# A change to a kernel

A Trainium2 kernel in Tile for eight cores. Each change is traced through the code before it is run; then its result is given, and at the end why.

## The inputs

From the reference program:

~~~python
D_MODEL = 1024
BATCH = 1
SEQ = 512
DEPTH = 2
GRID_W = 64
CTX_LEN = 256
ALPHA = (2 * DEPTH) ** 0.25
BETA = (8 * DEPTH) ** -0.25
LN_EPS = 1e-6
D_FF = ((math.ceil(8 * D_MODEL / 3) + 255) // 256) * 256
RWKV_HEAD = 64
D_A = 3 * D_MODEL // 4
H_A = D_A // RWKV_HEAD
DECAY_LORA = 64
ICL_LORA = 64
GATE_LORA = 128
GN_EPS = 64e-5
D_B = D_MODEL - D_A
POOL_WINDOWS = (2, 4, 8, 16)
POOL_GROUP = D_B // len(POOL_WINDOWS)
C_RW = 3 * D_A + 2 * DECAY_LORA + 2 * ICL_LORA + GATE_LORA
D_IN_EVEN = C_RW + D_B
NA_HEAD = 64
H_C = D_MODEL // NA_HEAD
NA_KH = 8
NA_KW = 16
N_EVEN = (DEPTH + 1) // 2
N_ODD = DEPTH // 2
kernel_name = 'rwkv7_pool_natten_hybrid_dit'
~~~

The reference program's inputs, by name, type and shape, before any split over the cores:

~~~text
x: bfloat16 [1, 512, 1024]
c: bfloat16 [1, 1024]
ctx: bfloat16 [1, 256, 1024]
c_ctx: bfloat16 [1024]
ada_w: bfloat16 [2, 1024, 6144]
ada_b: bfloat16 [2, 6144]
ln_g: bfloat16 [2, 2, 1024]
ln_b: bfloat16 [2, 2, 1024]
ffn_w1: bfloat16 [2, 1024, 2816]
ffn_w3: bfloat16 [2, 1024, 2816]
ffn_w2: bfloat16 [2, 2816, 1024]
ev_w_in: bfloat16 [1, 1024, 2944]
ev_shift_mu: bfloat16 [1, 2, 2688]
ev_w0: bfloat16 [1, 2, 768]
ev_w2: bfloat16 [1, 2, 64, 768]
ev_a0: bfloat16 [1, 2, 768]
ev_a2: bfloat16 [1, 2, 64, 768]
ev_g2: bfloat16 [1, 128, 768]
ev_k_k: bfloat16 [1, 768]
ev_k_a: bfloat16 [1, 768]
ev_r_k: bfloat16 [1, 12, 64]
ev_lnx_g: bfloat16 [1, 768]
ev_lnx_b: bfloat16 [1, 768]
ev_pool_w: bfloat16 [1, 4, 64, 64]
ev_pool_scale: bfloat16 [1, 256]
ev_w_out: bfloat16 [1, 1024, 1024]
od_w_in: bfloat16 [1, 1024, 3072]
od_rpb: bfloat16 [1, 16, 15, 31]
od_w_out: bfloat16 [1, 1024, 1024]
~~~

## The kernel

This version passes the check below. Parts that the changes do not touch are left out, as marked.

~~~python
import math
import numpy as np
import ml_dtypes
import concourse.bass as bass
from concourse.expressions import smin
from concourse import mybir
from concourse.kernels.custom_comms.mesh import tile_mesh_allgather_device, tile_mesh_alltoall_device
BF = mybir.dt.bfloat16
F32 = mybir.dt.float32
ALU = mybir.AluOpType
ACT = mybir.ActivationFunctionType
AX = mybir.AxisListType
RG = [list(range(8))]
D = 1024
DFF = 2816
NF = DFF // 128
ALPHA = 4 ** 0.25
LN_EPS = 1e-6
GN_EPS = 64e-5
CDEC = math.exp(-0.5)
NT = 768
NPA = 8
NPB = 6
NPC = 2
W = 800
LAT0 = 8
CTX0 = 536
WINDOWS = (2, 4, 8, 16)
DBG = []
def input_shard_spec():
    return {"ada_w": (None, None, ("core_a", "core_b", "hbm"))}
def _consts():
# ... lines 33 to 51 left out
    for cb, k0 in enumerate((0, 8, 24, 32)):
        c = 16 * cb + cc
        st = np.clip(c - 8, 0, 48)
        kc = k0 + np.arange(32)
        ok = (kc[None] >= st[:, None]) & (kc[None] < st[:, None] + 16)
        msk[:, cb] = np.where(ok, 0.0, -1e30)[:, None, :]
    cb16 = np.concatenate([ident, ones, blk, i64, ind2, masks.reshape(128, 640)], 1).astype(bf)
    cb2 = msk.reshape(128, 1024).astype(bf)
    pool = np.zeros((8, 128, 4, 96), np.float32)
    for R in range(8):
        for g, w in enumerate(WINDOWS):
            for base, n, T, woff, ooff in ((64 * R, 64, 512, 0, 0), (32 * R, 32, 256, 80, 64)):
                for i in range(n):
# ... lines 65 to 68 left out
                    pool[R, woff + i + 8, g, ooff + i] -= 1.0
    return cb16, pool.reshape(8 * 128, 384).astype(bf), cb2
def kernel(tc, ins, outs):
    nc = tc.nc
# ... lines 73 to 78 left out
    V = nc.vector
    S = nc.scalar
    G = nc.gpsimd
    PE = nc.tensor
    pid = nc.partition_id()
    hp = smin(pid, 5)
    def dbg(name, ap):
        if name in DBG:
            shp = list(ap.shape)
            t = nc.dram_tensor(name, shp, ap.dtype)
            nc.sync.dma_start(out=t[tuple(slice(None) for _ in shp)], in_=ap)
    def tables():
        tc.keep_in_program_order(S.preload_act_table_set("natural_log_exp_and_others"))
    def mm(o, l, r, start, stop, skip=False):
        PE.matmul(o, l, r, start=start, stop=stop, skip_group_check=skip)
    def warm(ps, tag, rhs, n, bufs=None):
        cols = rhs.shape[-1]
        j = ps.tile([128, 512], F32, name="junk", tag=tag, **({"bufs": bufs} if bufs else {}))
        for _ in range(n):
            mm(j[:, 0:cols], ident, rhs, True, True)
    def gather_pieces(pieces):
        with tc.collective(replica_groups=RG, shared_outs=[o for o, _ in pieces], sems=len(pieces)) as cc:
            for sem, (o, i) in zip(cc.sems, pieces):
                cc.remote_dma_broadcast_einops(o, i, remote_sem=sem, repeat="R p f -> S p R f")
            for sem, (o, i) in zip(cc.sems, pieces):
                cc.wait_inc(sem, 16, acquire=[o])
# ... lines 105 to 108 left out
    cb16 = cpool.tile([128, NB16], BF, name="cb16")
    epsc = cpool.tile([128, 2], F32, name="epsc")
    V.memset(epsc[:, 0:1], LN_EPS)
    V.memset(epsc[:, 1:2], GN_EPS)
    ident = cb16[:, 0:128]
    ones = cb16[:, 128:256]
    blk = cb16[:, 256:384]
    i64b = cb16[:, 384:448]
    ind2 = cb16[:, 448:450]
    masks = cb16[:, 450:1090].rearrange("p (d c) -> p d c", d=2)
    chain = []
    hold = []
    def gate(ins, dep, why="pace"):
        tc.add_manual_dep(ins.ins, dep.ins.name, mybir.DependencyInfo(mybir.DependencyClass.Sync, mybir.DependencyReason.DATA), reason=why)
    def bulk(out, in_):
        i = nc.sync.dma_start(out=out, in_=in_)
        while hold:
            gate(i, *hold.pop())
        if len(chain) >= 3:
            gate(i, chain[-3])
        chain.append(i)
        return i
    vecT = cpool.tile([128, 3, 128], BF, name="vecT")
    modb = cpool.tile([128, 2, 48], F32, name="modb")
    mod0 = cpool.tile([128, 48, 2], F32, name="mod0")
    mod1 = cpool.tile([128, 48, 2], F32, name="mod1")
    lnT = cpool.tile([128, 64], F32, name="lnT")
    pvec = cpool.tile([128, 24], F32, name="pvec")
    ctxw = cpool.tile([128, 24], F32, name="ctxw")
    poolsc = cpool.tile([128, 2], F32, name="poolsc")
    silu_c = cpool.tile([128, 8, 2], BF, name="silu_c")
# ... lines 140 to 143 left out
    hT = pH.tile([128, 8, W], BF, name="hT")
    xo = cpool.tile([128, 8, 96], BF, name="xo")
    wcols = pH.tile([128, 8, 1024], BF, name="wcols")
    aT = cpool.tile([128, 8, 96], BF, name="aT")
    def vrow(dst, src):
        nc.sync.dma_start(out=dst, in_=src)
    def srow(dst, src):
        S.dma_start(out=dst, in_=src)
# ... lines 152 to 155 left out
    rows = e1.tile([128, 3, 128], BF, name="rows")
    crow = e1.tile([16, 128], BF, name="crow")
    adaw = e1.tile([128, 8, 768], BF, name="adaw0")
    xtok = e1.tile([128, 6, 1024], BF, name="xtok")
    wsrc = ins["ev_w_in"][0].rearrange("(k p) f -> p k f", p=128)
    vrow(crow[0:8, :], ins["c"][0].rearrange("(k p) -> k p", p=128))
    vrow(crow[8:16, :], ins["c_ctx"].rearrange("(k p) -> k p", p=128))
    vrow(cb16[:, 0:128], cb16_d[:, 0:128])
    vrow(xtok[:, 0:4, :], ins["x"][0].rearrange("(j p) f -> p j f", p=128))
    vrow(xtok[:, 4:6, :], ins["ctx"][0].rearrange("(j p) f -> p j f", p=128))
# ... lines 166 to 180 left out
    vrow(rows[96:98, 0, :], ins["ev_pool_scale"][0].rearrange("(k p) -> k p", p=128))
    vrow(cb16[:, 128:], cb16_d[:, 128:])
    late = []
    def wcol(i, b0, n, dyn):
        c0 = bass.ds(hp * 128 + b0, 128) if dyn else slice(b0, b0 + n)
        late.append(nc.sync.dma_start(out=wcols[:, :, i * 128:i * 128 + n], in_=wsrc[:, :, c0]))
    wcol(1, 768, 128, True)
    wcol(3, 2304, 384, False)
    wcol(0, 0, 128, True)
    wcol(2, 1536, 128, True)
    wcol(6, 2688, 256, False)
    ms0 = tc.manual_schedule(engines={mybir.EngineType.PE, mybir.EngineType.Activation, mybir.EngineType.DVE})
    ms0.__enter__()
    tp0 = pe.tile([128, 1024], BF, name="tp0", tag="tp", bufs=2)
    PE.transpose(tp0[:, 0:16], crow[:], ident[0:16, 0:16])
    cth = e1.tile([128, 16], F32, name="cth")
    cf = e1.tile([128, 16], F32, name="cf")
# ... lines 198 to 202 left out
    xT = e1.tile([128, 8, NT], BF, name="xT")
    for k in range(8):
        tp = pe.tile([128, 1024], BF, name="tpx", tag="tp", bufs=2)
# ... lines 206 to 211 left out
    def mods(adaw_t, mps, dst_mine, dst_all, dst, layer, copy=V.tensor_copy):
        for t in range(6):
            for k in range(8):
                mm(mps[:, 2 * t:2 * t + 2], adaw_t(t)[:, k, :], silu_c[:, k, :], k == 0, k == 7)
        sent = copy(dst_mine[:].rearrange("p t c -> p (t c)"), mps)
        tile_mesh_allgather_device(tc, dst_all[:], dst_mine[:].rearrange("p t c -> p (t c)"), "R p f -> S p R f", replica_groups=RG)
        def finish():
            V.tensor_tensor(out=dst[:], in0=dst_all[:].rearrange("p r (t c) -> p (r t) c", c=2),
                            in1=modb[:, layer, :].unsqueeze(2).broadcast_to([128, 48, 2]), op=ALU.add)
            for o in (8, 32):
                V.tensor_scalar(out=dst[:, o:o + 8, :], in0=dst[:, o:o + 8, :], scalar1=1.0, scalar2=None, op0=ALU.add)
        return sent, finish
    mine0 = cpool.tile([128, 6, 2], F32, name="mine0")
    all0 = cpool.tile([128, 8, 12], F32, name="all0")
    mine1 = cpool.tile([128, 6, 2], F32, name="mine1")
    all1 = cpool.tile([128, 8, 12], F32, name="all1")
    mps0 = pe.tile([128, 12], F32, name="mps0", tag="mps")
    sent0, fin0 = mods(lambda t: adaw[:, :, t * 128:(t + 1) * 128], mps0[:], mine0, all0, mod0, 0)
    tpr = pe.tile([128, 1024], BF, name="tpr", tag="tp", bufs=2)
# ... lines 231 to 241 left out
    mu = cpool.tile([128, 6, 3], F32, name="mu")
# ... lines 243 to 247 left out
    omka = cpool.tile([128, 1], F32, name="omka")
    V.tensor_scalar(out=omka[:], in0=pvec[:, 11:12], scalar1=-1.0, scalar2=1.0, op0=ALU.mult, op1=ALU.add)
    warm(pe, "junk", cb16[:, 0:512], 7, 1)
    for i in late[1:]:
        gate(i, sent0, "behind the modulation gather")
# ... lines 253 to 262 left out
    hpool = pH.tile([128, 8, 128], BF, name="hpool")
# ... lines 264 to 267 left out
    dgs = pH.tile([128, 6, 3, 128], BF, name="dgs")
# ... lines 269 to 271 left out
    blkrk = cpool.tile([128, 128], BF, name="blkrk")
    V.tensor_scalar(out=blkrk[:], in0=blk, scalar1=pvec[:, 12:13], scalar2=None, op0=ALU.mult)
    onesd = cpool.tile([128, 128], BF, name="onesd")
    V.tensor_scalar(out=onesd[:], in0=ones, scalar1=1.0 / D, scalar2=None, op0=ALU.mult)
    blk64 = cpool.tile([128, 128], BF, name="blk64")
    V.tensor_scalar(out=blk64[:], in0=blk, scalar1=1.0 / 64, scalar2=None, op0=ALU.mult)
    ms0.__exit__(None, None, None)
    w2l = pH.tile([128, 128], BF, name="w2l")
    a2l = pH.tile([128, 128], BF, name="a2l")
    g2s = pH.tile([128, 768], BF, name="g2s")
    poolw = pH.tile([128, 2, 128], BF, name="poolw")
    poolm = pH.tile([128, 4, 96], BF, name="poolm")
# ... lines 284 to 297 left out
    def load_square(src):
        res = []
        for b in range(2):
            t = wpool.tile([128, 4, 1024], BF, name="wch", tag="wch")
            for o in (0, 2):
                bulk(t[:, o:o + 2, :], src.rearrange("(f p) c -> p f c", p=128)[:, 4 * b + o:4 * b + o + 2, :])
            res.append(t)
        return res
    def ffn_pieces(layer):
# ... lines 307 to 311 left out
        def load(pool, count):
            for _ in range(count):
                s, f0, n = todo.pop(0)
                if s is s2:
                    t = pool.tile([128, 4, 1024], BF, name="wch", tag="wch")
                    for o in range(0, n, 2):
                        bulk(t[:, o:o + 2, :], s2[:, f0 + o:f0 + o + 2, :])
                    w2t.append(t)
                else:
                    t = pool.tile([128, 8, 512], BF, name="wch", tag="wch")
                    for o in range(0, 8, 4):
                        bulk(t[:, o:o + 4, 0:n * 128], s[:, o:o + 4, f0 * 128:(f0 + n) * 128])
                    if s is s1:
                        w13.append([t])
                    else:
                        w13[-1].append(t)
        return load, (w13, w2t)
    adaw1 = []
    for b in range(2):
        t = wpool.tile([128, 8, 512], BF, name="wch", tag="wch")
        i = bulk(t[:, :, 0:384], ins["ada_w"][1].rearrange("(k p) f -> p k f", p=128)[:, :, b * 384:(b + 1) * 384])
        gate(i, sent0, "behind the modulation gather")
        adaw1.append(t)
    T1t = wpool.tile([128, 8, 512], BF, name="wch", tag="wch")
    T1 = T1t[:].rearrange("p a b -> p (a b)")[0:16, 0:1440].rearrange("p (h r m) -> p h r m", h=2, r=15)
# ... lines 337 to 341 left out
    btt = wpool.tile([128, 8, 512], BF, name="wch", tag="wch")
# ... lines 343 to 345 left out
    biasT = cpool.tile([128, 2, 4, 256], BF, name="biasT")
# ... lines 347 to 350 left out
    def bias_part(cb):
        V.tensor_tensor(out=biasT[:, :, cb, :], in0=btmp[:, :, (0, 1, 1, 2)[cb]].rearrange("p h i k -> p h (i k)"), in1=amask[:, cb].unsqueeze(1).broadcast_to([128, 2, 256]), op=ALU.add)
# ... lines 353 to 355 left out
    def ln_consts(pL, li, n, gmod, gm, nxt, last=False):
        nt = 2 if n > 64 else 1
        lg = lnT[:, 8 * li:8 * li + 8].unsqueeze(2).broadcast_to([128, 8, nt])
        lb = lnT[:, 32 + 8 * li:40 + 8 * li].unsqueeze(2).broadcast_to([128, 8, nt])
        small = pL.tile([128, 4, 8, 2], F32, name="lnS%d" % li)
        if last:
            G.tensor_copy(small[:, 0, :, 0:nt], lg)
            G.tensor_copy(small[:, 1, :, 0:nt], lb)
        else:
            mt, msc, msh = nxt
            sc_, sh_ = mt[:, 8 * msc:8 * msc + 8, 0:nt], mt[:, 8 * msh:8 * msh + 8, 0:nt]
            G.tensor_tensor(out=small[:, 0, :, 0:nt], in0=sc_, in1=lg, op=ALU.mult)
            G.tensor_tensor(out=small[:, 1, :, 0:nt], in0=sc_, in1=lb, op=ALU.mult)
            G.tensor_tensor(out=small[:, 1, :, 0:nt], in0=small[:, 1, :, 0:nt], in1=sh_, op=ALU.add)
            G.tensor_scalar(out=small[:, 2, :, 0:nt], in0=lg, scalar1=ALPHA, scalar2=None, op0=ALU.mult)
            G.tensor_scalar(out=small[:, 3, :, 0:nt], in0=lb, scalar1=ALPHA, scalar2=None, op0=ALU.mult)
        res = []
        for r, src in enumerate([gmod[:, 8 * gm:8 * gm + 8, :]] + [small[:, i] for i in range(2 if last else 4)]):
            t = pL.tile([128, 8, n], BF if r else F32, name="lnE%d_%d" % (li, r), tag="lnE%d" % r, bufs=1)
            G.tensor_copy(t[:, :, 0:64], src[:, :, 0:1].broadcast_to([128, 8, 64]))
            if n > 64:
                G.tensor_copy(t[:, :, 64:96], src[:, :, 1:2].broadcast_to([128, 8, 32]))
            res.append(t)
        return res
    ps2_c = tc.psum_pool(name="psP1", bufs=1)
# ... lines 381 to 383 left out
    m01t = pt2.tile([128, 2, NT], BF, name="m01t")
# ... lines 385 to 388 left out
    mhalf = cpool.tile([128, 12], F32, name="mhalf")
    V.memset(mhalf[:], -0.5)
    pbuf = [pt2.tile([128, 772], BF, name="pbuf%d" % i) for i in range(3)]
# ... lines 392 to 395 left out
    rT = p2.tile([128, NT], BF, name="rT")
    kT = pt2.tile([128, NT], BF, name="kT")
    vT = p2.tile([128, NT], BF, name="vT")
    kraw = pt2.tile([128, NT], BF, name="kraw")
    sq = pt2.tile([128, NT], BF, name="sq")
    gT = cpool.tile([128, 6, 96], BF, name="gT")
    AR = [p2.tile([128, 2, NT], BF, name="AR%d" % d) for d in range(2)]
    Bh = [p2.tile([128, NT], BF, name="Bh%d" % d) for d in range(2)]
    Kh = [p2.tile([128, NT], BF, name="Kh%d" % d) for d in range(2)]
    BKe = [p2.tile([128, 2, NT], BF, name="BKe%d" % d) for d in range(2)]
    PC = [p2.tile([128, 12], F32, name="PC%d" % d) for d in range(2)]
    kdsum = p2.tile([128, NT], BF, name="kdsum")
    c3 = lambda t: (t if isinstance(t, bass.AP) else t[:]).rearrange("p (c t) -> p c t", t=64)
    flat = lambda t: t[:].rearrange("p a b -> p (a b)")[:, 0:NT]
    wide = lambda nm, tg: ps2.tile([128, 2, 512], F32, name=nm, tag=tg, bufs=2)
    ms = tc.manual_schedule(engines={mybir.EngineType.PE, mybir.EngineType.Activation, mybir.EngineType.DVE})
    ms.__enter__()
    def proj(i):
        pp_ = wide("pp", "pp")
        for k in range(8):
            mm(pp_[:, 0, :], wcols[:, k, i * 128:(i + 1) * 128], hT[:, k, LAT0:LAT0 + 512], k == 0, k == 7)
            mm(pp_[:, 1, 0:256], wcols[:, k, i * 128:(i + 1) * 128], hT[:, k, CTX0:CTX0 + 256], k == 0, k == 7)
        return pp_
    def evac(i, pp_):
        V.tensor_copy(pbuf[i][:, 1:513], pp_[:, 0, :])
        S.copy(pbuf[i][:, 515:771], pp_[:, 1, 0:256])
    def shift(i, dst):
        pb = pbuf[i]
        sm = wide("sm", "sm")
        for m, sh in ((0, 0), (1, -1), (2, 1)):
            mm(sm[:, 0, :], dgs[:, i, m, :], pb[:, 1 + sh:513 + sh], m == 0, m == 2)
        for m, sh in ((0, 0), (1, -1), (2, 1)):
            mm(sm[:, 1, 0:256], dgs[:, i, m, :], pb[:, 515 + sh:771 + sh], m == 0, m == 2)
        return lambda: S.copy(dst[:], flat(sm))
# ... lines 430 to 435 left out
    p3b = pt2.tile([128, 3, 128], BF, name="p3b")
# ... lines 437 to 443 left out
    wasend = pt2.tile([128, 2, 96], BF, name="wasend")
    waall = pt2.tile([128, 8, 2, 96], BF, name="waall")
    gdt = pt2.tile([128, 112], F32, name="gdt")
    sgd = pt2.tile([128, 96], BF, name="sgd")
# ... lines 448 to 460 left out
    sig = [pt2.tile([128, NT], F32, name="sig%d" % d) for d in range(2)]
    aD = [pt2.tile([128, NT], BF, name="aD%d" % d) for d in range(2)]
    def lora(wl, which, dst, pc, d):
        ds_ = slice(64 * d, 64 * d + 64)
        z = wide("z", "sm" if which or d else "pp")
        mm(z[:, 0, :].rearrange("p (r t) -> p r t", r=8), wl[ds_, :], waall[ds_, :, which, 0:64], True, True)
        mm(z[:, 1, 0:256].rearrange("p (r t) -> p r t", r=8), wl[ds_, :], waall[ds_, :, which, 64:96], True, True)
        S.activation(dst[:], flat(z), ACT.Sigmoid, bias=pvec[:, pc + d:pc + d + 1])
# ... lines 469 to 471 left out
    ssv = pt2.tile([128, 12], F32, name="ssv")
    rn = pt2.tile([128, 12], F32, name="rn")
# ... lines 474 to 482 left out
    kk = pt2.tile([128, NT], BF, name="kk")
    kds = [p2.tile([128, NT], BF, name="kd%d" % d) for d in range(2)]
    bds = [pt2.tile([128, NT], BF, name="bd%d" % d) for d in range(2)]
    css = [pt2.tile([128, NT], F32, name="cs%d" % d) for d in range(2)]
    def scan(d):
        if d == 0:
            V.tensor_tensor_scan(out=css[0][:], data0=m01[0], data1=sig[0][:], initial=0.0, op0=ALU.mult, op1=ALU.add)
        else:
            V.tensor_tensor_scan(out=css[1][:, ::-1], data0=m01[1][:, ::-1], data1=sig[1][:, ::-1], initial=0.0, op0=ALU.mult, op1=ALU.add)
    def exps(d):
        cs = css[d]
        E = pt2.tile([128, 12, 66], BF, name="E%d" % d)
        Ei = pt2.tile([128, NT], BF, name="Ei%d" % d)
        if d == 0:
            G.memset(E[:, :, 1:2], 1.0)
            inc, exc, endc = E[:, :, 2:66], E[:, :, 1:65], c3(cs)[:, :, 63]
        else:
            G.memset(E[:, :, 64:65], 1.0)
            inc, exc, endc = E[:, :, 0:64], E[:, :, 1:65], c3(cs)[:, :, 0]
        S.activation(inc, c3(cs), ACT.Exp, scale=-CDEC)
        S.activation(Ei[:], cs[:], ACT.Exp, scale=CDEC)
        S.activation(PC[d][:], endc, ACT.Exp, scale=-CDEC)
        return inc, exc, Ei
    def keys(d, eng):
        eng.tensor_scalar(out=kds[d][:], in0=aD[d][:], scalar1=pvec[:, 11:12], scalar2=omka[:], op0=ALU.mult, op1=ALU.add)
        eng.tensor_tensor(out=kds[d][:], in0=kds[d][:], in1=kT[:], op=ALU.mult)
        eng.tensor_tensor(out=bds[d][:], in0=kk[:], in1=aD[d][:], op=ALU.mult)
    last_bk = None
    def chunked(d, ex):
        inc, exc, Ei = ex
        V.tensor_tensor(out=c3(AR[d][:, 0, :]), in0=c3(kk), in1=exc, op=ALU.mult)
        V.tensor_tensor(out=Bh[d][:], in0=bds[d][:], in1=Ei[:], op=ALU.mult)
        V.tensor_tensor(out=Kh[d][:], in0=kds[d][:], in1=Ei[:], op=ALU.mult)
        V.tensor_tensor(out=c3(AR[d][:, 1, :]), in0=c3(rT), in1=inc, op=ALU.mult)
        nonlocal last_bk
        pcb = PC[d][:].unsqueeze(2).broadcast_to([128, 12, 64])
        G.tensor_tensor(out=c3(BKe[d][:, 0, :]), in0=c3(Bh[d]), in1=pcb, op=ALU.mult)
        last_bk = G.tensor_tensor(out=c3(BKe[d][:, 1, :]), in0=c3(Kh[d]), in1=pcb, op=ALU.mult)
    scan(0)
    rnE = pt2.tile([128, 12, 64], BF, name="rnE")
    V.tensor_copy(rnE[:], rn[:].unsqueeze(2).broadcast_to([128, 12, 64]))
    scan(1)
    ex0 = exps(0)
    put_r()
    gps = wide("gps", "pp")
    for t in range(6):
        mm(gps[:, t // 3, (t % 3) * 96:(t % 3) * 96 + 96], g2s[:, t * 128:(t + 1) * 128], sgd[:], True, True)
    rnb = wide("rnb", "sm")
    for j in range(6):
        mm(rnb[:, j // 4, (j % 4) * 128:(j % 4) * 128 + 128], rnE[:, 2 * j:2 * j + 2, :].rearrange("p h c -> p (h c)"), ident, True, True)
    ppp = wide("ppp", "pp")
    for k in range(8):
        mm(ppp[:, 0, 0:256], hpool[:, k, :], wcols[:, k, 768:1024], k == 0, k == 7)
    V.tensor_tensor(out=kk[:], in0=kraw[:], in1=flat(rnb), op=ALU.mult)
    shift(2, vT)()
    keys(0, V)
    keys(1, G)
    ptok = pt2.tile([128, 256], BF, name="ptok")
    S.copy(ptok[:], ppp[:, 0, 0:256])
    mps1 = wide("mps1", "sm")
    sent1, fin1 = mods(lambda t: adaw1[t // 3][:, :, (t % 3) * 128:(t % 3) * 128 + 128], mps1[:, 0, 0:12], mine1, all1, mod1, 1, S.copy)
    pl = wide("pl", "sm")
    for g in range(4):
        mm(pl[64 * (g % 2):64 * (g % 2) + 64, 0, (g // 2) * 96:(g // 2) * 96 + 96], ptok[:, g * 64:(g + 1) * 64], poolm[:, g, :], True, True)
    pld = pt2.tile([128, 2, 96], BF, name="pld")
    ex1 = exps(1)
    S.copy(pld[:].rearrange("p a b -> p (a b)"), pl[:, 0, 0:192])
    for b in range(2):
        mm(pl[:, 1, b * 96:(b + 1) * 96], poolw[:, b, :], pld[:, b, :], True, True)
    for b in range(2):
        S.copy(gT[:, 3 * b:3 * b + 3, :].rearrange("p a b -> p (a b)"), gps[:, b, 0:288])
    chunked(0, ex0)
    chunked(1, ex1)
    for b in range(2):
        S.activation(aT[:, 6 + b, :], pl[:, 1, b * 96:(b + 1) * 96], ACT.Copy, scale=poolsc[:, b:b + 1])
    ms.__exit__(None, None, None)
    dbg("dbg_kk", kk[:])
    dbg("dbg_rT", rT[:])
    dbg("dbg_cs0", sig[0][:])
    ps2_c.__exit__(None, None, None)
    pt2_c.__exit__(None, None, None)
    pH_c.__exit__(None, None, None)
    axo = cpool.tile([128, 8, 96], BF, name="axo")
    G.tensor_scalar(out=axo[:], in0=xo[:], scalar1=ALPHA, scalar2=None, op0=ALU.mult)
    pE_c = tc.sbuf_pool(name="coef0", bufs=1)
    pE = pE_c.__enter__()
    cst0 = ln_consts(pE, 0, 96, mod0, 2, (mod0, 4, 3))
    wpoolB_c = tc.sbuf_pool(name="wpoolB", bufs=NPB)
    wpoolB = wpoolB_c.__enter__()
    load0(wpoolB, NPB - 3)
    p3_c = tc.sbuf_pool(name="chunk", side="right", bufs=4)
    p3 = p3_c.__enter__()
    ps3_c = tc.psum_pool(name="psC", bufs=1)
    ps3 = ps3_c.__enter__()
    h64 = [slice(64 * h, 64 * h + 64) for h in range(2)]
    Vt = p2.tile([128, 12, 64], BF, name="Vt")
    for half in range(2):
        tv = ps3.tile([128, 6, 64], F32, name="tv", tag="gp", bufs=2)
        for ck in range(6):
            sl = slice((6 * half + ck) * 64, (6 * half + ck) * 64 + 64)
            for h in range(2):
                mm(tv[h64[h], ck, :], vT[h64[h], sl], i64b[h64[h]], True, True)
        S.copy(Vt[:, 6 * half:6 * half + 6, :], tv[:])
    Yacc = p2.tile([128, NT], F32, name="Yacc")
    asend = p2.tile([128, 8, 96], BF, name="asend")
    arecv = p2.tile([128, 8, 96], BF, name="arecv")
    bonus = p2.tile([128, NT], BF, name="bonus")
    def bonus_part(o, n, tag, bufs):
        cfp = ps3.tile([128, 512], F32, name="cfp", tag=tag, bufs=bufs)
        mm(cfp[:, 0:n], blkrk[:], kdsum[:, o:o + n], True, True)
        yield
        V.tensor_tensor(out=bonus[:, o:o + n], in0=vT[:, o:o + n], in1=cfp[:, 0:n], op=ALU.mult)
        yield
        S.activation(bonus[:, o:o + n], bonus[:, o:o + n], ACT.Identity, bias=pvec[:, 14:15])
    def groupnorm(sl, ctx, warmup=False):
        tv_ = lambda t: t[:].rearrange("p (j t) -> p j t", t=128)[:, sl, :]
        y = tv_(Yacc)
        yq = p3.tile([128, 2, 2, 128], BF, name="yq", tag="yq", bufs=2)
        V.tensor_copy(yq[:, 0], y)
        S.activation(yq[:, 1], y, ACT.Square)
        yield
        st = ps3.tile([128, 2, 2, 128], F32, name="st", tag="gp", bufs=2)
        mm(st[:].rearrange("p a j t -> p (a j t)"), blk64[:], yq[:].rearrange("p a j t -> p (a j t)"), True, True)
        yield
        gv = p3.tile([128, 2, 2, 128], F32, name="gv", tag="gv", bufs=2)
        if warmup:
            warm(ps3, "gp", cb16[:, 0:512], 7, 2)
        else:
            yield
        rsg = p3.tile([128, 2, 128], BF, name="rsg", tag="rsg", bufs=2)
        S.activation(gv[:, 0], st[:, 0], ACT.Square)
        V.tensor_tensor(out=gv[:, 1], in0=st[:, 1], in1=gv[:, 0], op=ALU.subtract)
        V.tensor_tensor(out=yq[:, 0], in0=y, in1=st[:, 0], op=ALU.subtract)
        if not warmup:
            yield
        S.activation(gv[:, 0], gv[:, 1], ACT.Ln, bias=epsc[:, 1:2])
        yield
        S.activation(rsg[:], gv[:, 0], ACT.Exp, scale=-0.5)
        yield
        if warmup:
            warm(ps3, "gp", rsg[:].rearrange("p j t -> p (j t)"), 4, 2)
        V.scalar_tensor_tensor(out=yq[:, 1], in0=yq[:, 0], scalar=pvec[:, 13:14], in1=rsg[:], op0=ALU.mult, op1=ALU.mult)
        if not warmup:
            yield
        nb = 4 if ctx else 2
        dst = asend[:].rearrange("p (j b) t -> p j b t", b=nb)
        dst = dst[:, :, :, 64:96] if ctx else dst[:, sl, :, 0:64]
        sp_ = lambda t: t.rearrange("p j (b t) -> p j b t", b=nb)
        V.tensor_tensor(out=dst, in0=sp_(yq[:, 1]), in1=sp_(tv_(bonus)), op=ALU.add)
        yield
    Sf, Sb = [], []
    for d in range(2):
        s0 = p3.tile([128, 64], F32, name="S%d" % d, tag="S%d" % d, bufs=4)
        V.memset(s0[:], 0.0)
        b0 = p3.tile([128, 64], BF, name="Sb%d" % d, tag="Sb%d" % d, bufs=4)
        V.memset(b0[:], 0.0)
        Sf.append(s0)
        Sb.append(b0)
    seen = set()
    units = []
    for a_, b_ in ((4, 5), (5, 4), (0, 3), (1, 2), (2, 1), (3, 0)):
        units += [(a_, 0), (b_, 1)]
    CH = [(c, h) for c in range(2) for h in range(2)]
    def unit(ui, j, d):
        tsl = slice(j * 128, (j + 1) * 128)
        csl = [slice(j * 128 + c * 64, j * 128 + c * 64 + 64) for c in range(2)]
        GK = p3.tile([128, 2, 576], BF, name="GK", tag="GK", bufs=6)
        for c in range(2):
            gp = ps3.tile([128, 320], F32, name="gp", tag="gp", bufs=2)
            for h in range(2):
                hs = h64[h]
                ar = AR[d][hs, :, csl[c]]
                mm(gp[hs, 0:64], AR[d][hs, 0, csl[c]], Bh[d][hs, csl[c]], True, True)
                mm(gp[hs, 64:192].rearrange("p (a t) -> p a t", a=2), Kh[d][hs, csl[c]], ar, True, True)
                mm(gp[hs, 192:320].rearrange("p (a t) -> p a t", a=2), Bh[d][hs, csl[c]], ar, True, True)
            V.tensor_tensor(out=GK[:, c, 0:320], in0=gp[:], in1=masks[:, d], op=ALU.mult)
        yield
        spare = lambda t: dict(tag="gw%d" % t, bufs=1) if ui < 4 else dict(tag="gp", bufs=2)
        tr = ps3.tile([128, 2, 3, 64], F32, name="tr", **spare(0))
        for c, h in CH:
            hs = h64[h]
            for i, src in enumerate((BKe[d][hs, 0, csl[c]], BKe[d][hs, 1, csl[c]], AR[d][hs, 0, csl[c]])):
                mm(tr[hs, c, i, :], src, i64b[hs], True, True)
        S.copy(GK[:, :, 320:512], tr[:].rearrange("p c a t -> p c (a t)"))
        mv = ps3.tile([128, 2, 64], F32, name="mv", **spare(1))
        for c, h in CH:
            hs = h64[h]
            mm(mv[hs, c, :], GK[hs, c, 64:128], Vt[hs, 2 * j + c, :], True, True)
        S.copy(GK[:, :, 512:576], mv[:])
        yield
        X = p3.tile([128, 2, 192], BF, name="X", tag="X%d" % (ui % 4), bufs=2)
        G.tensor_tensor(out=X[:, :, 0:64], in0=GK[:, :, 192:256], in1=i64b.unsqueeze(1).broadcast_to([128, 2, 64]), op=ALU.add)
        xp = ps3.tile([128, 2, 192], F32, name="xp", tag="wk%d" % (ui % 4), bufs=1)
        for c, h in CH:
            q = h64[h]
            mm(xp[q, c, 64:128], GK[q, c, 0:64], GK[q, c, 192:256], True, True)
            mm(xp[q, c, 128:192], GK[q, c, 192:256], GK[q, c, 0:64], True, True)
        S.copy(X[:, :, 64:192], xp[:, :, 64:192])
        for lev in range(2, 7):
            yield
            xpw = ps3.tile([128, 512], F32, name="xp", tag="wk%d" % (ui % 4), bufs=1)
            xp = xpw[:, 0:384].rearrange("p (c a) -> p c a", c=2)
            Xn = p3.tile([128, 2, 192], BF, name="X", tag="X%d" % (ui % 4), bufs=2)
            for c, h in CH:
                q = h64[h]
                a, b = X[q, c, 64:128], X[q, c, 128:192]
                w_ = 128 if lev < 5 else 64
                mm(xp[q, c, 0:w_], b, X[q, c, 0:w_], True, True)
                if lev < 6:
                    mm(xp[q, c, 128:192], a, b, True, True)
            if lev < 5:
                S.copy(Xn[:, :, 64:192], xp[:, :, 64:192])
            elif lev == 5:
                S.copy(Xn[:, :, 128:192], xp[:, :, 128:192])
            if lev < 6:
                V.tensor_tensor(out=Xn[:, :, 0:64], in0=xp[:, :, 0:64], in1=X[:, :, 0:64], op=ALU.add)
            else:
                V.scalar_tensor_tensor(out=Xn[:, :, 0:64], in0=xp[:, :, 0:64], scalar=-1.0, in1=X[:, :, 0:64], op0=ALU.mult, op1=ALU.subtract)
            X = Xn
        yield
        pt = ps3.tile([128, 2, 128], F32, name="pt", tag="wk%d" % (ui % 4), bufs=1)
        for c, h in CH:
            q = h64[h]
            mm(pt[q, c, :], X[q, c, 0:64], GK[q, c, 448:576], True, True)
        PT = p3.tile([128, 2, 128], BF, name="PT", tag="PT", bufs=3)
        S.copy(PT[:], pt[:])
        yield
        gw = ps3.tile([128, 2, 4, 64], F32, name="gw", tag="gw%d" % d, bufs=1)
        for c, h in CH:
            q = h64[h]
            PA, PV = PT[q, c, 0:64], PT[q, c, 64:128]
            Qk, Qb, Bt, Kt, vv = GK[q, c, 128:192], GK[q, c, 256:320], GK[q, c, 320:384], GK[q, c, 384:448], Vt[q, 2 * j + c, :]
            mm(gw[q, c, 2, :], Kt, vv, c == 0, False, True)
            mm(gw[q, c, 3, :], vv, Qk, False, False, True)
            mm(gw[q, c, 2, :], Bt, PV, False, False, True)
            mm(gw[q, c, 0:2, :].rearrange("p a t -> p (a t)"), PA, GK[q, c, 256:384], False, True, True)
            mm(gw[q, c, 3, :], PV, Qb, False, False, True)
        GW = p3.tile([128, 2, 2, 64], BF, name="GW", tag="GW%d" % d, bufs=2)
        S.copy(GW[:, :, 1, :], gw[:, :, 1, :])
        V.tensor_tensor(out=GW[:, :, 0, :], in0=gw[:, :, 0, :], in1=AR[d][:, 1, tsl].rearrange("p (c t) -> p c t", c=2), op=ALU.add)
        last = ui >= len(units) - 2
        for cc in range(2):
            c = cc if d == 0 else 1 - cc
            yield
            ck = 2 * j + c
            if last and cc == 1:
                for h in range(2):
                    q = h64[h]
                    mm(gw[q, c, 3, :], Sb[d][q, :], GW[q, c, 0, :], False, True, True)
                continue
            for h in range(2):
                q = h64[h]
                mm(gw[q, c, 2, :], GW[q, c, 1, :], Sb[d][q, :], False, True, True)
            for h in range(2):
                q = h64[h]
                mm(gw[q, c, 3, :], Sb[d][q, :], GW[q, c, 0, :], False, True, True)
            bn = p3.tile([128, 64], BF, name="Sb%d" % d, tag="Sb%d" % d, bufs=4)
            if last:
                V.scalar_tensor_tensor(out=bn[:], in0=Sf[d][:], scalar=PC[d][:, ck:ck + 1], in1=gw[:, c, 2, :], op0=ALU.mult, op1=ALU.add)
                Sb[d] = bn
                continue
            sn = p3.tile([128, 64], F32, name="S%d" % d, tag="S%d" % d, bufs=4)
            V.scalar_tensor_tensor(out=sn[:], in0=Sf[d][:], scalar=PC[d][:, ck:ck + 1], in1=gw[:, c, 2, :], op0=ALU.mult, op1=ALU.add)
            G.tensor_copy(bn[:], sn[:])
            Sf[d], Sb[d] = sn, bn
        yv = Yacc[:, tsl].rearrange("p (c t) -> p c t", c=2)
        if j not in seen:
            seen.add(j)
            S.copy(yv, gw[:, :, 3, :])
        else:
            V.tensor_tensor(out=yv, in0=yv, in1=gw[:, :, 3, :], op=ALU.add)
    gens = [unit(ui, j, d) for ui, (j, d) in enumerate(units)]
    live = []
    tick = 0
    norms = []
    def kd_part(op, other, o):
        V.tensor_tensor(out=kdsum[:, o:o + 384], in0=other[0][:, o:o + 384], in1=other[1][:, o:o + 384], op=op)
    def step(g_):
        return next(g_, "done") != "done"
    with tc.manual_schedule(engines={mybir.EngineType.PE, mybir.EngineType.Activation, mybir.EngineType.DVE}):
        while gens or live:
            if gens and (tick < 2 or tick % 2 == 0):
                live.append([gens.pop(0), 0])
            for e_ in sorted(live, key=lambda e: 0 if e[1] >= 8 else 1 if e[1] <= 1 else 2):
                e_[1] += 1
                if not step(e_[0]):
                    live.remove(e_)
                    if not gens and len(live) == 2:
                        norms.append(groupnorm(slice(1, 3), False))
            if tick in (16, 18, 20, 22):
                bias_part((tick - 16) // 2)
            if tick in (17, 19):
                kd_part(ALU.add, kds, 192 * (tick - 17))
            if tick in (21, 23):
                kd_part(ALU.mult, (kdsum, rT), 192 * (tick - 21))
            if tick == 23:
                norms.append(groupnorm(slice(4, 6), True))
            if tick == 24:
                norms.append(bonus_part(512, 256, "gp", 2))
            if tick in (25, 27):
                norms.append(bonus_part(128 * (tick - 25), 256, "wk%d" % (tick // 27), 1))
            norms = [g_ for g_ in norms if step(g_)]
            if tick == 23:
                fin1()
            tick += 1
        norms.insert(0, groupnorm(slice(0, 4, 3), False, True))
        while norms:
            norms = [g_ for g_ in norms if step(g_)]
        warm(ps3, "gp", asend[:].rearrange("p r t -> p (r t)")[:, 0:512], 3, 2)
    ps3_c.__exit__(None, None, None)
    p3_c.__exit__(None, None, None)
    dbg("dbg_Y", Yacc[:])
    tile_mesh_alltoall_device(tc, arecv[:], asend[:], replica_groups=RG)
    exch = V.tensor_tensor(out=aT[:, 0:6, :], in0=arecv[:, 0:6, :], in1=gT[:], op=ALU.mult)
    hold.append((exch, "behind the attention exchange"))
    load0(wpoolB, 3)
    dbg("dbg_aT", aT[:])
    p2_c.__exit__(None, None, None)
    pL_c = tc.sbuf_pool(name="late", bufs=1)
    pL = pL_c.__enter__()
    load0(wpool, 18 - NPB - (NPA - 2))
    odw = pL.tile([128, 8, 384], BF, name="odw")
    osrc = ins["od_w_in"][0].rearrange("(k p) f -> p k f", p=128)
    for i in range(3):
        bulk(odw[:, :, i * 128:(i + 1) * 128], osrc[:, :, bass.ds(pid * 128 + i * 1024, 128)])
    p5_c = tc.sbuf_pool(name="tail", side="right", bufs=1)
    p5 = p5_c.__enter__()
    marks = {}
    def residual_ln(ps, yps, axo, cst, n, sp, nm, last=False, later=False):
        zz = sp.tile([128, 8, 2, n], BF, name="zz" + nm, tag="zz")
        tmp = sp.tile([128, 8, n], BF, name="tmp" + nm, tag="tmp")
        fl = lambda t: t.rearrange("p k t -> p (k t)")
        for b in range(2):
            ks = slice(4 * b, 4 * b + 4)
            V.tensor_tensor(out=tmp[:, ks, :], in0=yps[b], in1=cst[0][:, ks, :], op=ALU.mult)
            V.tensor_tensor(out=zz[:, ks, 0, :], in0=tmp[:, ks, :], in1=axo[:, ks, :], op=ALU.add)
            S.activation(zz[:, ks, 1, :], zz[:, ks, 0, :], ACT.Square)
        warm(ps, "stat", fl(tmp[:, 4:8]), 4)
        stp = ps.tile([128, 2, n], F32, name="stp", tag="stat")
        for k in range(8):
            mm(stp[:].rearrange("p a t -> p (a t)"), onesd[:], zz[:, k].rearrange("p a t -> p (a t)"), k == 0, k == 7)
        warm(ps, "stat", fl(zz[:, 0]), 9)
        sv = sp.tile([128, 3, n], F32, name="sv" + nm, tag="sv")
        rs = sp.tile([128, 2, n], BF, name="rs" + nm, tag="rs")
        S.activation(sv[:, 1], stp[:, 0], ACT.Square)
        V.tensor_tensor(out=sv[:, 2], in0=stp[:, 1], in1=sv[:, 1], op=ALU.subtract)
        S.activation(sv[:, 1], sv[:, 2], ACT.Ln, bias=epsc[:, 0:1])
        S.activation(rs[:, 0], sv[:, 1], ACT.Exp, scale=-0.5)
        V.tensor_tensor(out=rs[:, 1], in0=stp[:, 0], in1=rs[:, 0], op=ALU.mult)
        bc = lambda i: rs[:, i].unsqueeze(1).broadcast_to([128, 8, n])
        nx = sp.tile([128, 8, n], BF, name="nx" + nm, tag="nx")
        if last or later:
            h = [sp.tile([128, 4, n], BF, name="mh%d%s" % (b, nm), tag="mh%d" % b) for b in range(2)]
        else:
            h = sp.tile([128, 8, n], BF, name="mh" + nm, tag="mh")
        if last or later:
            nx2 = sp.tile([128, 8, n], BF, name="ny" + nm, tag="tmp")
            warm(ps, "stat", fl(rs[:]), 12)
            with tc.manual_schedule(engines={mybir.EngineType.DVE}):
                for b in range(2):
                    ks = slice(4 * b, 4 * b + 4)
                    bh = lambda i: rs[:, i].unsqueeze(1).broadcast_to([128, 4, n])
                    V.tensor_tensor(out=nx2[:, ks], in0=zz[:, ks, 0, :], in1=bh(0), op=ALU.mult)
                    V.tensor_tensor(out=nx[:, ks], in0=nx2[:, ks], in1=bh(1), op=ALU.subtract)
                    V.tensor_tensor(out=nx2[:, ks], in0=nx[:, ks], in1=cst[1][:, ks], op=ALU.mult)
                    marks[nm] = V.tensor_tensor(out=h[b][:], in0=nx2[:, ks], in1=cst[2][:, ks], op=ALU.add)
            if last:
                return h, None
        else:
            V.tensor_tensor(out=tmp[:], in0=zz[:, :, 0, :], in1=bc(0), op=ALU.mult)
            warm(ps, "stat", fl(rs[:]), 8)
            V.tensor_tensor(out=nx[:], in0=tmp[:], in1=bc(1), op=ALU.subtract)
            warm(ps, "stat", fl(nx[:, 0:4]), 4)
            V.tensor_tensor(out=tmp[:], in0=nx[:], in1=cst[1][:], op=ALU.mult)
            marks[nm] = V.tensor_tensor(out=h[:], in0=tmp[:], in1=cst[2][:], op=ALU.add)
        ax = pL.tile([128, 8, n], BF, name="ax" + nm)
        def rest():
            i = G.tensor_tensor(out=ax[:], in0=nx[:], in1=cst[3][:], op=ALU.mult)
            if later:
                gate(i, marks[nm], "behind the gather")
            marks[nm + "x"] = G.tensor_tensor(out=ax[:], in0=ax[:], in1=cst[4][:], op=ALU.add)
        if later:
            return h, ax, rest
        rest()
        return h, ax
    def wout(ps, wt, act_, n):
        res = []
        for b in range(2):
            y = ps.tile([128, 4, n], F32, name="yo", tag="yo")
            for kk_ in range(4):
                for k in range(8):
                    mm(y[:, kk_, :], wt[k // 4][:, k % 4, (4 * b + kk_) * 128:(4 * b + kk_ + 1) * 128], act_[:, k, :], k == 0, k == 7)
            res.append(y[:])
        return res
    def ffn(ps, w, h, n, sp, nm):
        w13, w2t = w
        u = sp.tile([128, NF, n], BF, name="u" + nm)
        for g, (f0, m) in enumerate(groups):
            p1 = ps.tile([128, 4, n], F32, name="p1", tag="p1")
            p3_ = ps.tile([128, 4, n], F32, name="p3", tag="p3")
            for i in range(m):
                for k in range(8):
                    mm(p1[:, i, :], w13[g][0][:, k, i * 128:(i + 1) * 128], h[:, k, :], k == 0, k == 7)
            for i in range(m):
                for k in range(8):
                    mm(p3_[:, i, :], w13[g][1][:, k, i * 128:(i + 1) * 128], h[:, k, :], k == 0, k == 7)
            sl = sp.tile([128, 4, n], BF, name="sl" + nm, tag="sl" + nm, bufs=2)
            S.activation(sl[:, 0:m, :], p1[:, 0:m, :], ACT.Silu)
            V.tensor_tensor(out=u[:, f0:f0 + m, :], in0=sl[:, 0:m, :], in1=p3_[:, 0:m, :], op=ALU.mult)
        res = []
        for b in range(2):
            y = ps.tile([128, 4, n], F32, name="yo", tag="yo")
            for kk_ in range(4):
                for f in range(NF):
                    mm(y[:, kk_, :], w2t[f // 4][:, f % 4, (4 * b + kk_) * 128:(4 * b + kk_ + 1) * 128], u[:, f, :], f == 0, f == NF - 1)
            res.append(y[:])
        return res
    psT_c = tc.psum_pool(name="psT", bufs=2)
# ... lines 901 to 909 left out
    load1(wpoolB, 2)
    before = len(chain)
    load1(wpoolB, NPB - 2)
    load1(wpool, 6)
    Hall = [pL.tile([128, 8, 4, 96], BF, name="Hall%d" % b) for b in range(2)]
    gather_pieces([(Hall[b][:].rearrange("p r k t -> p r (k t)"), h2[b][:].rearrange("p k t -> p (k t)")) for b in range(2)])
    warm(psT, "stat", h2[1][:].rearrange("p k t -> p (k t)"), 14)
    rest2()
    gate(chain[before], marks["b"], "behind the gather")
# ... lines 919 to 929 left out
    qT = p6.tile([128, 512], BF, name="qT")
    kT1 = p6.tile([128, NT], BF, name="kT1")
# ... lines 932 to 934 left out
    osend = p6.tile([128, 8, 64], BF, name="osend")
    orecv = p6.tile([128, 8, 64], BF, name="orecv")
    vTw = p6.tile([128, 5, 256], BF, name="vTw")
    Vw = p6.tile([128, 10, 128], BF, name="Vw")
    st_ = {}
    outs5 = [(0, latv, 512), (128, latv, 512), (128, ctxv, 256), (256, latv, 512), (256, ctxv, 256)]
    acc = [ps6.tile([128, 512], F32, name="qkv", tag="sc" if c0 < 256 else "pv", bufs=3) for c0, _, _ in outs5]
    def project(i, half):
        c0, view, n = outs5[i]
        for k in range(4 * half, 4 * half + 4):
            mm(acc[i][:, 0:n].rearrange("p (r t) -> p r t", r=8), odw[:, k, c0:c0 + 128], view(k), k == 0, k == 7)
        return acc[i]
    def scores(u):
        cb, h = u // 2, u % 2
        hs = h64[h]
        sc = ps6.tile([128, 512], F32, name="sc", tag="sc", bufs=3)
        qv = qT[hs, cb * 128:(cb + 1) * 128]
        kv = kT1[hs, 0:512].rearrange("p (r c) -> p r c", r=8)[:, :, K0[cb]:K0[cb] + 32]
        mm(sc[:, 0:256], ident, biasT[:, h, cb, :], True, False, True)
        mm(sc[:, 0:256].rearrange("p (i k) -> p i k", i=8), qv, kv, False, True, True)
        mm(sc[:, 256:512], qv, kT1[hs, 512:768], True, True, True)
        st_[u] = sc
    def softmax(u):
        sc = st_[u]
        mx = p6.tile([128, 4], F32, name="mx", tag="mx", bufs=5)
        P = p6.tile([128, 512], BF, name="P", tag="P", bufs=3)
        V.reduce_max(out=mx[:, 0:1], in_=sc[:], axis=AX.X)
        V.tensor_scalar(out=mx[:, 1:2], in0=mx[:, 0:1], scalar1=-1.0, scalar2=None, op0=ALU.mult)
        S.activation(P[:], sc[:], ACT.Exp, bias=mx[:, 1:2], accum_out=mx[:, 2:3])
        st_[u] = (mx, P)
    def scaler(u):
        mx, P = st_[u]
        dr = p6.tile([128, 128], BF, name="dr", tag="dr", bufs=2)
        V.reciprocal(mx[:, 3:4], mx[:, 2:3])
        V.tensor_scalar(out=dr[:], in0=ident, scalar1=mx[:, 3:4], scalar2=None, op0=ALU.mult)
        st_[u] = (dr, P)
    def transposed(u):
        dr, P = st_[u]
        pT = ps6.tile([128, 4, 128], F32, name="pT", tag="pv", bufs=3)
        for i in range(4):
            mm(pT[:, i, :], P[:, i * 128:(i + 1) * 128], dr[:], True, True)
        Pa = p6.tile([128, 2, 128], BF, name="Pa", tag="Pa", bufs=2)
        Pb = p6.tile([128, 2, 128], BF, name="Pb", tag="Pb", bufs=2)
        V.tensor_copy(Pa[:], pT[:, 0:2, :])
        S.copy(Pb[:], pT[:, 2:4, :])
        st_[u] = (Pa, Pb)
    def output(u):
        cb, h = u // 2, u % 2
        Pa, Pb = st_.pop(u)
        if h == 0:
            st_["o"] = ps6.tile([128, 128], F32, name="op", tag="o", bufs=2)
        op_ = st_["o"]
        for i in range(4):
            vi = 2 * cb + i if i < 2 else 8 + i - 2
            mm(op_[h64[h], :], Vw[:, vi, 64 * h:64 * h + 64], (Pa if i < 2 else Pb)[:, i % 2, :], i == 0, i == 3)
        if h == 1:
            S.copy(osend[:, :, 16 * cb:16 * cb + 16], op_[:].rearrange("p (r c) -> p r c", r=8))
    with tc.manual_schedule(engines={mybir.EngineType.PE, mybir.EngineType.Activation, mybir.EngineType.DVE}):
# ... lines 993 to 1012 left out
        for i0, n in ((0, 4), (4, 6)):
            vt_ = ps6.tile([128, 1024], BF, name="vt_", tag="pv", bufs=3)
# ... lines 1015 to 1019 left out
        for u in range(8):
# ... lines 1021 to 1029 left out
            if u >= 4:
                warm(ps6, "sc", cb16[:, 0:512], 2, 3)
    tile_mesh_alltoall_device(tc, orecv[:], osend[:], replica_groups=RG)
    dbg("dbg_o", orecv[:])
    warm(ps6, "sc", osend[:].rearrange("p r t -> p (r t)"), 4, 3)
    oT = pL.tile([128, 8, 64], BF, name="oT")
    V.tensor_copy(oT[:], orecv[:])
# ... lines 1037 to 1050 left out
    for b in range(2):
        t = wpool.tile([128, 8, 512], BF, name="wch", tag="wch")
        t = t[:].rearrange("p a b -> p (a b)").rearrange("p (h r f) -> p h r f", h=2, r=8)
        xall += [t[0:64, 0], t[0:64, 1]]
    for q in range(4):
        fin = psU.tile([64, 256], BF, name="fin", tag=("p1", "p3")[q % 2])
        for k in range(2):
            PE.transpose(fin[:, k * 128:(k + 1) * 128], xb[q // 2][:, 2 * (q % 2) + k, :], ident[:])
        t = p7.tile([64, 256], BF, name="xs%d" % q)
        (V.tensor_copy if q % 2 else S.copy)(t[:], fin[:])
        xs.append(t)
    gather_pieces([(xall[q], xs[q][:]) for q in range(4)])
    for q in range(4):
# ... lines 1064 to 1067 left out
~~~

## The check

Each version is built for the chip and then run in the instruction-level simulator with its race detector on. The run must end, and the outputs must be finite and agree with the reference within bounds. A version can fail by a data race, a semaphore race, a deadlock, NaN or inf, wrong values, a read of memory that it has not written, or a refusal by the build. The simulator fills memory that was never written with NaN and refuses most reads of bytes that still belong to an earlier tile. Tile gives a tile its slot at its first write; tiles of one tag take their slots in the order in which the code first writes them, while other ready work may be reordered; a deadlock over slots is found when the kernel is built.

## Change 1, to the kernel above

~~~diff
--- before.py
+++ after.py
@@ -595,21 +595,22 @@
         yield
         S.activation(bonus[:, o:o + n], bonus[:, o:o + n], ACT.Identity, bias=pvec[:, 14:15])
     def groupnorm(sl, ctx, warmup=False):
+        nt = sl.stop - sl.start
         tv_ = lambda t: t[:].rearrange("p (j t) -> p j t", t=128)[:, sl, :]
         y = tv_(Yacc)
-        yq = p3.tile([128, 2, 2, 128], BF, name="yq", tag="yq", bufs=2)
+        yq = p3.tile([128, 2, nt, 128], BF, name="yq", tag="yq%d" % nt, bufs=2)
         V.tensor_copy(yq[:, 0], y)
         S.activation(yq[:, 1], y, ACT.Square)
         yield
-        st = ps3.tile([128, 2, 2, 128], F32, name="st", tag="gp", bufs=2)
+        st = ps3.tile([128, 2, nt, 128], F32, name="st", tag="gp", bufs=2)
         mm(st[:].rearrange("p a j t -> p (a j t)"), blk64[:], yq[:].rearrange("p a j t -> p (a j t)"), True, True)
         yield
-        gv = p3.tile([128, 2, 2, 128], F32, name="gv", tag="gv", bufs=2)
+        gv = p3.tile([128, 2, nt, 128], F32, name="gv", tag="gv%d" % nt, bufs=2)
         if warmup:
-            warm(ps3, "gp", cb16[:, 0:512], 7, 2)
+            warm(ps3, "gp", cb16[:, 0:512], 6, 2)
         else:
             yield
-        rsg = p3.tile([128, 2, 128], BF, name="rsg", tag="rsg", bufs=2)
+        rsg = p3.tile([128, nt, 128], BF, name="rsg", tag="rsg%d" % nt, bufs=2)
         S.activation(gv[:, 0], st[:, 0], ACT.Square)
         V.tensor_tensor(out=gv[:, 1], in0=st[:, 1], in1=gv[:, 0], op=ALU.subtract)
         V.tensor_tensor(out=yq[:, 0], in0=y, in1=st[:, 0], op=ALU.subtract)
@@ -620,7 +621,7 @@
         S.activation(rsg[:], gv[:, 0], ACT.Exp, scale=-0.5)
         yield
         if warmup:
-            warm(ps3, "gp", rsg[:].rearrange("p j t -> p (j t)"), 4, 2)
+            warm(ps3, "gp", cb16[:, 0:512], 2, 2)
         V.scalar_tensor_tensor(out=yq[:, 1], in0=yq[:, 0], scalar=pvec[:, 13:14], in1=rsg[:], op0=ALU.mult, op1=ALU.mult)
         if not warmup:
             yield
@@ -769,6 +770,8 @@
                     live.remove(e_)
                     if not gens and len(live) == 2:
                         norms.append(groupnorm(slice(1, 3), False))
+                    if not gens and len(live) == 1:
+                        norms.append(groupnorm(slice(3, 4), False))
             if tick in (16, 18, 20, 22):
                 bias_part((tick - 16) // 2)
             if tick in (17, 19):
@@ -785,7 +788,7 @@
             if tick == 23:
                 fin1()
             tick += 1
-        norms.insert(0, groupnorm(slice(0, 4, 3), False, True))
+        norms.insert(0, groupnorm(slice(0, 1), False, True))
         while norms:
             norms = [g_ for g_ in norms if step(g_)]
         warm(ps3, "gp", asend[:].rearrange("p r t -> p (r t)")[:, 0:512], 3, 2)
~~~

### Trace

1. The diff, hunk by hunk.
 - `groupnorm` gains `nt = sl.stop - sl.start`. `yq`, `gv`, `rsg` take shape `nt` and tags `yq%d`, `gv%d`, `rsg%d` in SBUF pool `p3`, `bufs=2` each; `st` (PSUM, tag `gp`) takes `nt`.
 - First `warm` on tag `gp`: 7 matmuls become 6.
 - Second `warm`: 4 on `rsg` become 2 on `cb16[:, 0:512]`.
 - The tick loop appends `groupnorm(slice(3, 4), False)` when one unit is live.
 - The tail norm covers `slice(0, 1)`, not `slice(0, 4, 3)`.

2. Is tile 3 of `Yacc` complete when its norm starts? `units` is (4,0),(5,1),(5,0),(4,1),(0,0),(3,1),(1,0),(2,1),(2,0),(1,1),(3,0),(0,1). Launches fall at tick 0, tick 1, then every even tick, so unit 9 starts at tick 16, unit 10 at 18, unit 11 at 20. A unit has 11 yields (1 after `GK`, 1 after `mv`, 5 levels, 1 before `pt`, 1 after `PT`, 2 in the `cc` loop) and ends on its 12th step. Unit 9 ends at tick 27, unit 10 at 29, unit 11 at 31.
 At tick 27 `len(live)` is 2, and tiles 1 and 2 are complete. At tick 29 it is 1, with unit 10 = (3,0) just finished; (3,1) was unit 5. The length-1 test is met once. The append occurs after that unit's `V.tensor_tensor(out=yv, ...)`, so V precedes it in program order, and Tile inserts the dependency for `S.activation(yq[:, 1], y, ACT.Square)`. Tile 0 waits for unit 11, and its norm is created after the loop. Coverage is 4-5, 1-2, 3, 0: every tile once.

3. Is `bonus` for tile 3 (columns 384 to 511) written first? `bonus_part(256, 256, "wk1", 1)` starts at tick 27 and emits its final `S.activation` at tick 29. The new norm reads `bonus` on its eighth step: ticks 29, 30, 31 give steps 1 to 3, so step 8 is the fifth pass of the tail loop. Writer precedes reader.

4. Do the `gp` slots deadlock? `groupnorm(slice(1, 3))` writes `st` at tick 28 and last reads it at tick 30 (step 4). It stands before the new generator in `norms`, so at tick 30 those reads are emitted before the new `st` is written. The new one's reads fall in tail pass 1, before the tail norm writes its own `st` in pass 2. In pass 3 the junk tile takes the other of the two slots. Each `warm` uses one tile and its matmuls have start and stop set. No waiting cycle results. An `st` with `nt=1` is 1024 bytes, inside one bank.

5. Are the shapes legal? With `slice(3, 4)`, `tv_` gives `[128, 1, 128]`; `asend` as `p (j b) t` with b=2 has four `j`, so the destination is `[128, 1, 2, 64]`, matching `sp_`. With `slice(4, 6)` and `ctx`, b=4 gives two `j` and `nt` is 2. The matmul over `st` has 256 columns with `nt=1` and 512 with `nt` 2. The operand `cb16[:, 0:512]` was loaded long before, inside 1090 columns. All three `slice` arguments have a start and a stop.

6. Do the new tags fit? Previously three norms shared one set of slots; now `p3` holds two sets. The new set, per partition, is `yq1` 512 × 2 = 1024, `gv1` 1024 × 2 = 2048, `rsg1` 256 × 2 = 512: 3584 bytes. The old set stays, as `slice(4, 6)` and `slice(1, 3)` need `nt=2`.

7. How close is the pool total? Pools open together while `p3` is: `cpool`, `wpool`, `p2`, `pE`, `wpoolB`, `p3`; `p2_c.__exit__` comes later. Bytes per partition, without padding:
 - `wpoolB`: 6 × 8192 = 49152.
 - `wpool`: its opening is left out. The use `load0(wpool, 18 - NPB - (NPA - 2))` beside a two-tile square fits `NPA` = 8 slots: 65536.
 - `p2`: rT, vT 3072; AR 6144; Bh, Kh 6144; BKe 6144; PC 96; kdsum 1536; kds 3072; Vt 1536; Yacc 3072; asend, arecv, bonus 4608. Sum 35424.
 - `pE`: lnS 256, the F32 coefficient 3072, four BF at 1536 = 6144. Sum 9472.
 - `cpool`, printed tiles: cb16 2180, epsc 8, vecT 768, modb and mod0 and mod1 1152, lnT 256, pvec and ctxw 192, poolsc 8, silu_c 32, xo and aT and axo 4608, mine 96, all 768, mu 72, omka 4, blkrk and onesd and blk64 768, biasT 4096, gT 1152, mhalf 48. Sum 16208.
 - `p3` before: yq 2048, gv 4096, rsg 1024, S 2048, Sb 1024, GK 6 × 2304 = 13824, X 8 × 768 = 6144, PT 1536, GW 2048. Sum 33792.

8. Total before: 49152 + 65536 + 35424 + 9472 + 16208 + 33792 = 209584. The Trainium skill's SBUF page gives 224 KiB active less 16 KiB of DMA descriptor scratch, about 208 KiB, which is 212992. The old version leaves 3408 bytes. The new total is 213168, which is 176 over. Padding to 32 bytes per tile raises both totals by about 208, to 209792 and 213376. Any left-out tile in these pools only adds. Does an old tag shrink to compensate? `yq2`, `gv2`, `rsg2` keep `bufs=2` at full size, and PSUM savings do not return SBUF. No line closes the suspicion. What remains uncertain is the exact usable limit ("about" 208 KiB) and the unseen `wpool` line.

9. Does anything else change ordering? The second `warm` loses its read of `rsg`, but that matmul fed only a junk tile, so no data used later depended on it. Slots of `yq1` are used by two concurrent norms, within `bufs=2`.

10. Weighing: order, slots, values and shapes close. The one open place is space in `p3`, where 3584 new bytes meet 3408 spare. A refusal for lack of SBUF comes at build, ahead of any run, and does not depend on a schedule. The forecast is that the build refuses the kernel, with doubt because the overflow is only a few hundred bytes.

Verdict before the run: the build refuses it (chance of passing: 35 in 100).

### Result

The version was refused by the build.

~~~text
ValueError: Not enough space for pool "chunk" with 36.5 kb per partition, max_allocated=0 in MemoryType.SB. There was 35.71875 kb per partition left
Pool allocated at kernel.py:574
~~~

## Trying a fix

Steps 6 to 8 found this fault: pool "chunk" is `p3`, its 36.5 kb are the trace's 33792 + 3584 bytes, and 35.71875 kb left makes it 800 bytes over. A repair must free 800 bytes; `gv`, with the shortest life, can share two slots.

~~~diff
--- before.py
+++ after.py
@@ -606,5 +606,5 @@
         mm(st[:].rearrange("p a j t -> p (a j t)"), blk64[:], yq[:].rearrange("p a j t -> p (a j t)"), True, True)
         yield
-        gv = p3.tile([128, 2, nt, 128], F32, name="gv", tag="gv%d" % nt, bufs=2)
+        gv = p3.tile([128, 2, nt, 128], F32, name="gv", tag="gv", bufs=2)
         if warmup:
             warm(ps3, "gp", cb16[:, 0:512], 6, 2)
~~~

One tag `gv` saves 2048 bytes: 35328 fit in 36576. The risk is a slot deadlock. Tile 3 writes `gv` in tail pass 1; tiles 4-5 last read theirs at tick 28. Tile 0 writes in pass 3; tiles 1-2 last read in pass 1. Both slots are free in time. Sharing `yq` would deadlock at tick 29, so it stays split. A hidden fault remains possible, but unlikely. Chance of passing: 90 in 100.

The patched version passed the check.

The run confirms that one `gv` tag makes the pool fit and no deadlock over its slots follows; it was not run on a chip. The patch cures the fault for the check and gives up only the half-size `gv` slots. The words "with the shortest life" above are false: `gv` spans steps 4 to 6 of a norm without warm-up, `rsg` 6 to 7; sharing `rsg` would free 512 bytes, too few alone.

## Why change 1 failed

Without `offset=`, two tags do not share slots, and a pool reserves every tag's slots at full size. Tiles of one tag share its `bufs` slots, each sized to the largest of them. So smaller tiles save nothing while another norm still needs the larger set. Before the change, all norms shared one set, which left the pool 2784 bytes spare.

On a chip. The build refuses this version, so no program exists and nothing reaches a chip.

The trace in hindsight. Steps 6 to 8 decided it: the added bytes and the base of `p3` recount correctly. Step 8's margin is false: "The old version leaves 3408 bytes", where the message leaves 36576 − 33792 = 2784; its "176 over" is 800, and step 10 repeats "3408 spare". The total behind that margin rested on a guessed 8 slots for `wpool`, whose opening is left out, and on printed tiles only. The result settles the doubt over the space left for this pool. The tick counts, bonus order and `gp` slots recount correctly, and the check found no second fault in the patched version. Step 5 miscounts: it speaks of "All three `slice` arguments", but the changed code calls `groupnorm` with four, `slice(4, 6)`, `slice(1, 3)`, `slice(3, 4)` and `slice(0, 1)`; each has a start and a stop, so its conclusion on shapes stands.

To carry over. When a tag is split by shape, count both sets of slots at full `bufs`, since the old set stays as long as any caller uses the larger shape. Where a pool is within a few KiB of the limit, check first which tiles of one tag are really live together.
